# Forward pass of a hybrid attention, retention, state-space and RWKV layer stack

A Trainium2 kernel in Tile, and a series of changes to it. Each change is traced through the code, then its result is given.

The kernel keeps activations as [128, 512] fp32 tiles and forms dense products on TensorE from operands split into a high and a low part, accumulating three matmuls in PSUM per 128-wide block of the contraction. In the `rwkv` phase six head pairs run in order: the generator `prep(i)` builds `SV`, `PR`, `bkt` and `TK` for a pair, `chain(i)` carries the state through eight chunks of 64 tokens, and `fin(i)` normalises and gates the result. The loop over `s` interleaves one step of `chain(i)`, one of `prep(i + 1)`, the memory attention and some dense projections, so yields decide the emission order. Tiles come from tagged rings of SBUF and PSUM slots, and Tile derives the semaphores between engines from the tile accesses. VectorE and ScalarE evacuate PSUM, and DMAs move weights and spilled tiles.

## The inputs

The reference program's inputs, by name, type and shape:

~~~text
x: float32 [1, 512, 1024]
c: float32 [1, 1024]
positions: int32 [1, 512]
norm_g: float32 [2, 1024]
w_ada: float32 [2, 1024, 3072]
b_ada: float32 [2, 3072]
w_in: float32 [2, 1024, 6680]
conv_w: float32 [2, 4, 1536]
conv_b: float32 [2, 1536]
dt_bias: float32 [2, 16]
a_log: float32 [2, 16]
d_skip: float32 [2, 16]
ssd_norm_g: float32 [2, 1024]
b_forget: float32 [2, 8]
w_out: float32 [2, 2048, 1024]
final_g: float32 [1024]
mem_2: float32 [1, 256, 1024]
ffn_pre_norm_2: float32 [2, 1024]
ffn_pre_w_in_2: float32 [2, 1024, 5632]
ffn_pre_w_out_2: float32 [2, 2816, 1024]
mix_norm_2: float32 [2, 1024]
ffn_post_norm_2: float32 [2, 1024]
ffn_post_w_in_2: float32 [2, 1024, 5632]
ffn_post_w_out_2: float32 [2, 2816, 1024]
mem_norm_2: float32 [2, 1024]
mem_w_kv_2: float32 [2, 1024, 512]
mem_q_norm_2: float32 [2, 64]
mem_k_norm_2: float32 [2, 64]
a_w_in_2: float32 [1, 1024, 2816]
a_shift_mu_2: float32 [1, 2560]
a_w0_2: float32 [1, 768]
a_w_up_2: float32 [1, 64, 768]
a_a0_2: float32 [1, 768]
a_a_up_2: float32 [1, 64, 768]
a_g_up_2: float32 [1, 128, 768]
a_kk_scale_2: float32 [1, 768]
a_k_a_2: float32 [1, 768]
a_r_k_2: float32 [1, 12, 64]
a_lnx_g_2: float32 [1, 768]
a_lnx_b_2: float32 [1, 768]
a_w_out_2: float32 [1, 1024, 1024]
b_w_q_2: float32 [1, 1024, 1024]
b_q_norm_2: float32 [1, 64]
b_w_out_2: float32 [1, 512, 1024]
kv_norm_2: float32 [1024]
kv_w_2: float32 [1024, 1536]
kv_k_norm_2: float32 [64]
rel_bias_2: float32 [32, 12]
~~~

## The kernel

This version passes the check below. Parts that the changes do not touch are left out, as marked.

~~~python
import math
from contextlib import ExitStack, contextmanager
from itertools import chain as chain_
import numpy as np
import concourse.bass as bass
import concourse.tile as tile
from concourse import mybir
F32 = mybir.dt.float32
F32R = mybir.dt.float32r
BF16 = mybir.dt.bfloat16
I32 = mybir.dt.int32
AF = mybir.ActivationFunctionType
ALU = mybir.AluOpType
AX = mybir.AxisListType
P = 128
T = 512
NT = T // P
D = 1024
KD = D // P
FF = 2816
KF = FF // P
NEG = -1e30
RW = 768
NRT = RW // P
HD = 64
NW = (4, 2, 2)
NBA, NBB = 11, 9
DP = 2.2
DP2 = 1.0
EO = 3
NF = 4
QF = (1, 2, 2, 2, 2, 2)
NE = 7
MK = 5
NA = 2
KW = 0
MP = 1.5
IP = (0, 0)
PA = (0, 2, 4, 6)
PB = (0, 2, 4, 6)
PC = ()
MM = 0
SP = (1, 0, 1, 0)
PN = ('ffn3', 'rwkv', 'ffn1', 'ffn0')
PS = ('dil', 'rwkv')
HK = 1
MQ = 4
def _t5_bucket(dist):
    max_exact = 16
    d_f = np.maximum(dist, 1).astype(np.float32)
    large = max_exact + (
        np.log(d_f / np.float32(max_exact)) / np.float32(math.log(2048 / max_exact)) * np.float32(16)
    ).astype(np.int32)
    large = np.minimum(large, 31)
    return np.where(dist < max_exact, dist, large)
_CST = [("ident", P), ("caus", P), ("negm", P), ("rwm", P), ("sel", P), ("bd", P), ("freq", 1)]
CST_OFF = {}
_o = 0
for _n, _w in _CST:
    CST_OFF[_n] = (_o, _w)
    _o += _w
CST_W = _o
UW = 896
def _constants():
    f = np.float32
    r = np.arange(P)
    parts = {}
    parts["ident"] = np.eye(P, dtype=f)
    parts["caus"] = (r[None, :] >= r[:, None]).astype(f)
    parts["negm"] = np.where(r[None, :] > r[:, None], f(NEG), f(0.0)).astype(f)
    s, t = (r % 64)[:, None], (r % 64)[None, :]
    parts["rwm"] = np.where(r[None, :] < 64, s < t, s <= t).astype(f)
    sel = np.zeros((P, P), f)
    sel[P - 1, :] = 1.0
    parts["sel"] = sel
    parts["bd"] = ((r[:, None] // 64) == (r[None, :] // 64)).astype(f)
    half = 64
    fr = (f(10000.0) ** (-np.arange(half, dtype=f) / f(half))).astype(f)
    parts["freq"] = np.concatenate([fr, fr])[:, None]
    cst = np.concatenate([parts[n] for n, _ in _CST], axis=1).astype(f)
    dec = np.zeros((P, 4, T), f)
    diff = (np.arange(T)[None, :] - r[:, None]).astype(np.float64)
    for h in range(4):
        lg = float(np.log(np.float32(1.0 - 2.0 ** (-5.0 - h))))
        dec[:, h, :] = np.where(diff >= 0, np.exp(lg * np.maximum(diff, 0.0)) * 128 ** -0.5, 0.0)
    oh = np.zeros((33, UW), f)
    d1 = 127 - np.arange(256)
    for o, d, win, dil in ((0, 255 - np.arange(384), 128, 1), (384, 4 * d1, 512, 4), (640, 4 * d1, 2048, 16)):
        j = o + np.arange(len(d))
        oh[_t5_bucket(np.maximum(d, 0)), j] = 1.0
        oh[32, j] = np.where((d >= 0) & (d <= win) & (d % dil == 0), 0.0, NEG)
    dsel = np.zeros((P, 4, P + 1), f)
# ... lines 93 to 97 left out
_VEC = []
# ... lines 99 to 104 left out
VEC_OFF = {}
# ... lines 106 to 109 left out
VEC_W = _o
def _cols(v):
    return np.asarray(v).reshape(-1, P).T
def _mt(w):
    k, m = w.shape
    return np.ascontiguousarray(w.reshape(k // P, P, m // P, P).transpose(2, 1, 0, 3))
def _tm(w):
    k, n = w.shape
    return np.ascontiguousarray(w.reshape(k // P, P, n).transpose(1, 0, 2))
# ... lines 119 to 194 left out
class Prog:
    def __init__(self, tc, a, out, ctx, upto=99):
        self.tc, self.nc, self.a, self.out, self.upto = tc, tc.nc, a, out, upto
        self.sb = ctx.enter_context(tc.tile_pool(name="sb", bufs=1))
        self.dp = ctx.enter_context(tc.tile_pool(name="dp", bufs=1, space=bass.MemoryType.DRAM))
        self.n = 0
        self.ph = self.pph = None
        self.nt, self.np, self.cur = {}, {}, "G"
    @contextmanager
    def phase(self, name, t, p):
        self.nm = name
        old = self.ph, self.pph, self.nt, self.np, self.cur
        with self.tc.tile_pool(name=name, bufs=1) as self.ph, \
                self.tc.tile_pool(name=name + "_p", bufs=1, space=bass.MemoryType.PSUM) as self.pph:
            self.nt, self.np, self.cur = t, p, "G"
            yield
        self.ph, self.pph, self.nt, self.np, self.cur = old
# ... lines 212 to 222 left out
    def name(self, s):
        self.n += 1
        return f"{s}_{self.n}"
    def own(self, s, shape=None, bufs=1, tag=None, dt=F32):
        return self.ph.tile(shape or [P, T], dt, name=self.name(s), tag=tag or s, bufs=bufs)
    def xsp(self, s="xs", dt=F32, shape=None):
        return self.sb.tile(shape or [P, T], dt, name=self.name(s), tag="xs", bufs=16)
    def xr(self, s="X", dt=F32, shape=None):
        return self.sb.tile(shape or [P, T], dt, name=self.name(s), tag="xr", bufs=KD)
    def tmp(self, s="t", dt=F32, shape=None):
        c = self.cur
        if isinstance(self.nt[c], str):
            c = self.nt[c]
        return self.own(s, shape, self.nt[c], "t" + c, dt)
    def small(self, s, shape, bufs=2, dt=F32):
        return self.sb.tile(shape, dt, name=self.name(s), tag=s, bufs=bufs)
    def keep(self, s, shape, dt=F32):
        return self.sb.tile(shape, dt, name=s, tag=s, bufs=1)
    def ps(self):
        self.np["n"] = n = self.np.get("n", 0) + 1
        return self.pw(self.np.get("dense", ("ps",))[n % len(self.np.get("dense", ("ps",)))])
    def pw(self, tag=None):
        tag = tag or "p" + self.cur
        if isinstance(self.np[tag], str):
            tag = self.np[tag]
        return self.pph.tile([P, T], F32, name=self.name(tag), tag=tag, bufs=self.np[tag])
    def tt(self, o, x, y, op):
        self.nc.vector.tensor_tensor(o, x, y, op=op)
    def mul(self, o, x, y):
        self.tt(o, x, y, ALU.mult)
    def add(self, o, x, y):
        self.tt(o, x, y, ALU.add)
    def sub(self, o, x, y):
        self.tt(o, x, y, ALU.subtract)
    def ts(self, o, x, s1, op0, s2=None, op1=None):
        if op1 is None:
            self.nc.vector.tensor_scalar(o, x, s1, None, op0=op0)
        else:
            self.nc.vector.tensor_scalar(o, x, s1, s2, op0=op0, op1=op1)
    def stt(self, o, x, s, y, op0, op1):
        self.nc.vector.scalar_tensor_tensor(o, x, s, y, op0=op0, op1=op1)
    def ptt(self, o, x, y, op):
        self.nc.gpsimd.tensor_tensor(o, x, y, op=op)
    def act(self, o, x, f, bias=None, scale=None, accum=None):
        kw = {}
        if bias is not None:
            kw["bias"] = bias
        if scale is not None:
            kw["scale"] = scale
        if accum is not None:
            kw["accum_out"] = accum
        self.last = self.nc.scalar.activation(o, x, f, **kw)
    def copy(self, o, x):
        self.nc.scalar.copy(o, x)
    def vcopy(self, o, x):
        self.nc.vector.tensor_copy(o, x)
    def mm(self, o, l, r, start=True, stop=True):
        self.last = self.nc.tensor.matmul(o, l, r, start=start, stop=stop)
    def tr(self, o, x):
        n = x.shape[0]
        self.nc.tensor.transpose(o, x, self.ident[0:n, 0:n])
    def mm3(self, o, wh, wl, xh, xl, start, stop):
        self.mm(o, wh, xh, start, False)
        self.mm(o, wh, xl, False, False)
        self.mm(o, wl, xh, False, stop)
    def vec(self, n, i=0, w=1):
        o = VEC_OFF[n][0] + i
        return self.vecs[:, o:o + w]
    def cst(self, n):
        o, w = CST_OFF[n]
        return self.csts[:, o:o + w]
    def wsplit(self, src):
        n, m = src.shape[1], src.shape[2]
        raw = self.sb.tile([P, n, m], F32, name=self.name("raw"), tag="raw", bufs=NW[0])
        self.nc.sync.dma_start(raw, src)
        hi = self.sb.tile([P, n, m], F32R, name=self.name("whi"), tag="whi", bufs=NW[1])
        self.copy(hi, raw)
        lo = self.sb.tile([P, n, m], F32R, name=self.name("wlo"), tag="wlo", bufs=NW[2])
        self.sub(lo, raw, hi.bitcast(F32))
        return hi, lo
    def split(self, hi, lo, x, g=None, pool=False):
        if g is None:
            self.copy(hi, x)
            if pool:
                self.ptt(lo, x, hi.bitcast(F32), ALU.subtract)
            else:
                self.sub(lo, x, hi.bitcast(F32))
        else:
            self.act(hi, x, AF.Copy, scale=g)
            self.stt(lo, x, g, hi.bitcast(F32), ALU.mult, ALU.subtract)
    def newx(self):
        return [(self.xsp("xh", F32R), self.xsp("xl", F32R)) for _ in range(KD)]
    def fms(self, w, xs, ps, start=True, stop=True):
        w, pre = w if isinstance(w, tuple) else (w, None)
        nk = w.shape[1]
        for c in range(0, nk, 8):
            n = min(8, nk - c)
            wh, wl = pre or self.wsplit(w[:, c:c + n])
            for k in range(n):
                h, l = xs[c + k]
                self.mm3(ps[:, 0:h.shape[-1]], wh[:, k], wl[:, k], h, l, start and c + k == 0, stop and c + k == nk - 1)
                yield
    def fm(self, w, xs, ps=None, start=True, stop=True):
        if ps is None:
            ps = self.ps()
        for _ in self.fms(w, xs, ps, start, stop):
            pass
        return ps
    def tok(self, x, out, strided=False):
        nt = x.shape[-1] // P
        pt = self.pw()
        for c in range(nt):
            self.tr(pt[:, c * P:(c + 1) * P], x[:, c::nt] if strided else x[:, c * P:(c + 1) * P])
        self.copy(out, pt[:, 0:nt * P].rearrange("p (c x) -> p c x", c=nt))
    def rsqrt(self, x, shape):
# ... lines 338 to 358 left out
    def stat(self, k, final=False):
        if k == 0:
            self.acc = self.small("acc", [P, T], 1)
        self.sumsq(self.acc, self.X[k], k == 0, None, self.nm in PS)
        if final:
            if k == 0:
                self.accf = self.xsp("accf")
            self.sumsq(self.accf, self.X[k], k == 0, self.vec("final", k), self.nm in PS)
    def norm_rb(self):
        self.rb = self.bcast(self.rstd_tok(self.acc, self.col_d, 1e-6))
# ... lines 369 to 381 left out
    def rstd_tok(self, acc, col, eps):
        nt = acc.shape[-1] // P
        ps = self.pw()
        for c in range(nt):
            self.mm(ps[:, c:c + 1], acc[:, c * P:(c + 1) * P], col)
        ms = self.small("ms", [P, NT], 2)
        self.ts(ms[:, 0:nt], ps[:, 0:nt], eps, ALU.add)
        return self.rsqrt(ms[:, 0:nt], [P, nt])
    def bcast_ps(self, tok):
        nt = tok.shape[-1]
        ps = self.pw()
        for c in range(nt):
            self.tr(ps[:, c * P:(c + 1) * P], tok[:, c:c + 1].to_broadcast([P, P]))
        return ps[:, 0:nt * P]
    def bcast(self, tok, out=None):
        ps = self.bcast_ps(tok)
        if out is None:
            out = self.small("rb", [P, T], 1)
        o = out[:, 0:ps.shape[-1]]
        self.copy(o, ps)
        return o
    def head_rstd(self, sqs, eps, nt, floor=None):
        n = len(sqs)
        ps = self.pw()
        for i, s in enumerate(sqs):
            for c in range(nt):
                o = (c * n + i) * 2
# ... lines 409 to 414 left out
    def head_bcast(self, y, tag=None):
        nt = y.shape[1]
        ps = self.pw(tag)
        yb = self.tmp("yb", shape=[P, nt, 2, HD])
        self.copy(yb, y.unsqueeze(3).to_broadcast([P, nt, 2, HD]))
        for c in range(nt):
            self.tr(ps[:, c * P:(c + 1) * P], yb[:, c].rearrange("p h x -> p (h x)"))
        return ps
    def setup(self):
# ... lines 424 to 431 left out
        self.onesd = self.keep("onesd", [P, 8])
        for i, v in enumerate((1.0 / D, 4.0 / D, 4.0 / P, 1.0, 0.5 * math.pi, 0.0)):
            nc.vector.memset(self.onesd[:, i:i + 1], v)
        self.col_d, self.col_4d, self.col_4p, self.col_1, self.col_pi2 = (self.onesd[:, i:i + 1] for i in range(5))
# ... lines 436 to 443 left out
        self.xd = self.dp.tile([KD, P, T], F32, name="xd", tag="xd")
        self.mkvd = [[self.dp.tile([P, 2, 256], F32, name=f"{n}{l}", tag=f"{n}{l}") for n in ("mkd", "mvd")] for l in range(2)]
# ... lines 446 to 482 left out
    def memload(self, l, pool):
        self.mk, self.mv = (pool.tile([P, 2, 256], F32, name=f"{n}{l}", tag=n) for n in ("mkT", "mv"))
        for t, d in zip((self.mk, self.mv), self.mkvd[l]):
            self.nc.sync.dma_start(t, d)
# ... lines 487 to 512 left out
    def silu2(self, out, ps):
        th = self.tmp("th")
        self.act(th, ps, AF.Tanh, scale=0.5)
        self.stt(out, th, 1.0, ps, ALU.add, ALU.mult)
    def modulation(self, l):
# ... lines 518 to 523 left out
        for part in ((2,) if l == 0 else (1, 0, 2)):
            acc = self.own("macc", [P, 1024])
            for k in range(KD):
                w = self.sb.tile([P, 1024], F32, name=self.name("wad"), tag="raw", bufs=NW[0])
# ... lines 528 to 588 left out
    def mixer(self, l, xold, hook):
        nc, a = self.nc, self.a
        X = self.X
        rest = []
        W = [a[f"wdt{l}"]] + [a[f"win{l}"][m] for m in range(52)]
# ... lines 594 to 606 left out
        shift, gs = self.mod[l][0:2]
        for k, x in enumerate(X):
            if l == 0:
                if k % 2 == 0 and k:
                    next(g)
                self.act(x, x, AF.Copy, scale=gs[:, k:k + 1])
                self.ptt(x, x, rb, ALU.mult)
            else:
                self.stt(x, x, gs[:, k:k + 1], rb, ALU.mult, ALU.mult)
        for k, (h, lo) in enumerate(xs):
            if l == 0 and k % 2 == 0:
                next(g)
                if k == KW:
# ... lines 620 to 638 left out
        def attn():
            for i in range(4):
                yield from self.fox(l, i, W, xs)
            if l == 0:
                self.rope()
            for h in range(4):
                yield from self.retention(l, h, W, xs)
# ... lines 646 to 649 left out
        WO = a[f"wout{l}"]
# ... lines 651 to 662 left out
        ms = []
        for k, x in enumerate(self.fmix + self.rmix):
            h = self.own("mh", bufs=NBA, tag="bA", dt=F32R)
            lo = self.own("ml", bufs=NBB, tag="bB", dt=F32R)
# ... lines 667 to 678 left out
    def ssd(self, l, W, xs):
# ... lines 680 to 702 left out
        for c in range(NT):
            self.tr(pt[:, c * n:(c + 1) * n], xx[:, c * P:(c + 1) * P])
        x = pt[:, 0:NT * n]
        e, z, L = (self.tmp(s, shape=[P, NT * n]) for s in "ezL")
# ... lines 707 to 735 left out
        for c in range(NT):
            self.tr(pr[0:n, c * P:(c + 1) * P], adt[:, c, 0:n])
        self.copy(xx, pr[0:n])
        self.drow = drow = self.dp.tile([n, T], F32, name=f"drow{l}", tag=f"drow{l}")
# ... lines 740 to 745 left out
        self.act(el, plv, AF.Exp)
        self.sub(wd, plv, acum)
        self.act(wd, wd, AF.Exp)
        yield
        acc2 = self.own("acc2")
        for g in range(2):
# ... lines 752 to 764 left out
            for i in range(4):
# ... lines 766 to 768 left out
                for c in range(NT):
                    self.tr(px[:, c * P:(c + 1) * P], xst[:, c * P:(c + 1) * P])
                pv = px.rearrange("p (c h x) -> p c h x", c=NT, h=2)
                h0 = 8 * g + 2 * i
# ... lines 773 to 776 left out
            S = [None]
# ... lines 778 to 794 left out
            for i in range(4):
# ... lines 796 to 799 left out
                for hh in range(2):
# ... lines 801 to 805 left out
                    M = self.tmp("M", shape=[P, NT, P])
                    self.sub(M, ab.rearrange("p (c x) -> p c x", c=NT), acum[:, :, h:h + 1].to_broadcast([P, NT, P]))
                    self.act(M, M, AF.Relu, scale=-1.0)
                    self.act(M, M, AF.Exp, scale=-1.0)
# ... lines 810 to 822 left out
                self.mul(y, y, sz)
                self.sumsq(acc2, y, g == 0 and i == 0)
                self.ssdy.append(y)
                yield
        self.rb2 = self.bcast(self.rstd_tok(acc2, self.col_d, 4e-6), self.own("rb2"))
    def fox(self, l, i, W, xs):
# ... lines 829 to 833 left out
        yield
        pk = self.fm(W[25 + i], xs)
        fk = bB("fk")
        self.copy(fk, pk)
        yield
        fv = bB("fv", [P, NT, P])
# ... lines 840 to 875 left out
        for j in range(NT):
            o = []
            for hh in range(2):
                pT = self.pw()
                for qb in range(j, NT):
                    f = off[qb] + j * P
                    self.tr(pT[:, qb * P:(qb + 1) * P], Ps[hh][:, f:f + P])
                t = bB("PT")
                (self.copy if hh else self.vcopy)(t[:, j * P:T], pT[:, j * P:T])
# ... lines 885 to 892 left out
    def rot(self, ps, o):
        t = self.tmp("rt")
        self.copy(t[0:HD], ps[HD:P])
        self.copy(t[HD:P], ps[0:HD])
        self.mul(o, ps, self.cos)
        self.mul(t, t, self.sin)
        self.add(o, o, t)
# ... lines 900 to 939 left out
    def norm_gain(self, g):
        xs = self.newx()
        for k in range(KD):
            self.split(*xs[k], self.X[k], g(k))
        return xs
    def xold(self, m):
        self.X[m] = self.xr()
        self.nc.sync.dma_start(self.X[m], self.xd[m])
    def norm_whole(self, g):
        self.norm_rb()
        xs = self.newx()
        for k in range(KD):
            t = self.tmp("h")
            self.stt(t, self.X[k], self.vec(g, k), self.rb, ALU.mult, ALU.mult)
            self.split(*xs[k], t, pool=k % 8 in PA)
        return xs
    def ffn(self, l, nm, first=False, spill=False, final=False, stat=True, hook=None):
# ... lines 957 to 968 left out
        for half in range(2):
            hs = []
            for m in range(half * KF // 2, (half + 1) * KF // 2):
                p0 = self.fm(W1[m], xs)
# ... lines 973 to 978 left out
                self.mul(up, up, gt)
                hh, hl = (self.own("hs", bufs=26, tag="hs", dt=F32R) for _ in range(2))
                self.split(hh, hl, up)
                hs.append((hh, hl))
            if first and half == 0:
                r1 = self.bcast(self.r1t, self.own("r1"))
                for k in range(KD):
                    self.stt(X[k], X[k], self.vec("final", k), r1, ALU.mult, ALU.mult)
            for m in range(KD):
                if half and hook and m == HK:
                    next(hook)
                ps = self.fm(W2[m][:, half * KF // 2:(half + 1) * KF // 2], hs)
                self.stt(X[m], ps, 0.25, X[m], ALU.mult, ALU.add)
                if half and not final:
                    self.stat(m)
                if half and spill:
                    self.nc.sync.dma_start(self.xd[m], X[m])
                if half and final:
                    self.nc.sync.dma_start(self.out[:, m], X[m])
    def memattn(self, qt, alloc, out):
# ... lines 999 to 1007 left out
        for i in range(2):
            rl = self.own("mrl", [P, NT, 2], 2)
            PT = [None, None]
            for hh in range(2):
# ... lines 1012 to 1030 left out
                for kb in range(2):
                    pT = self.pw()
                    for qb in range(NT):
                        self.tr(pT[:, qb * P:(qb + 1) * P], Ps[qb // 2][:, qb % 2, kb * P:(kb + 1) * P])
                    (self.copy if kb else self.vcopy)(PT[hh][kb], pT)
                yield
# ... lines 1037 to 1048 left out
    def shifts(self, m, o):
        ps = self.ps()
        yield from self.fms(self.a["awin"][m], self.xs, ps)
        self.act(o, ps, AF.Copy, scale=self.mu1[:, m:m + 1])
        self.stt(o[:, 1:T], ps[:, 0:T - 1], self.vec("mu", m), o[:, 1:T], ALU.mult, ALU.add)
    def shifted(self, m, o):
        for _ in self.shifts(m, o):
            pass
        return o
    def loras(self):
        self.mu1 = self.mp.tile([P, 20], F32, name="mu1", tag="mu1")
        self.ts(self.mu1, self.vec("mu", 0, 20), -1.0, ALU.mult, 1.0, ALU.add)
        self.lo = lo = self.shifted(0, self.xr("lo"))
        self.act(lo[0:HD], lo[0:HD], AF.Tanh)
        self.gl = gl = self.shifted(1, self.mp.tile([P, T], F32, name="gl", tag="gl"))
        self.act(gl, gl, AF.Tanh, scale=0.5)
        self.ts(gl, gl, 0.5, ALU.mult, 0.5, ALU.add)
    def rwkv(self):
# ... lines 1067 to 1070 left out
        W = a["awin"]
        NCH = T // HD
        CE = -0.5 * math.exp(-0.5)
        NU = 12 * NCH
        cv = lambda t: t.rearrange("p (c x) -> p c x", c=NCH)
        hs = [slice(0, HD), slice(HD, P)]
        scan = self.xr("scan")
        nc.sync.dma_start(scan, a["scan"])
# ... lines 1079 to 1087 left out
        lo, gl, shifted = self.lo, self.gl, self.shifted
        K, BK, KR, ECs, VT, qm = {}, [], [], [], [], []
        ascr = self.dp.tile([12, NCH, HD, HD], F32, name="ascr", tag="ascr")
        def keyproj(i0, i1):
            for i in range(i0, i1):
                K[i] = self.tmp("k")
                yield from self.shifts(2 + i, K[i])
        def keys(i0, i1):
            for i in range(i0, i1):
# ... lines 1097 to 1117 left out
                G = self.tmp("G")
# ... lines 1119 to 1125 left out
                bk = self.own("bk", [P, NCH, 2, HD], 7)
                kr = self.own("kr", [P, NCH, 2, HD], NRT)
                ec = self.own("ec", [P, NCH], NRT)
                self.act(ec, cv(G)[:, :, HD - 1], AF.Exp)
                ECs.append(ec)
# ... lines 1131 to 1136 left out
                BK.append(bk)
                KR.append(kr)
                for hh in range(2):
                    pA = self.pw()
                    for c in range(NCH):
                        self.mm(pA[0:HD, c * HD:(c + 1) * HD], bk[hs[hh], c, 0], kr[hs[hh], c, 0])
                    At = self.tmp("At", shape=[P, NCH, HD])
                    self.mul(At[0:HD], cv(pA[0:HD]), self.cst("rwm")[0:HD, 0:HD].unsqueeze(1).to_broadcast([HD, NCH, HD]))
                    nc.sync.dma_start(ascr[2 * i + hh].rearrange("c s t -> s c t"), At[0:HD])
                yield
        def memq():
            for i in range(2):
                ps = self.ps()
                yield from self.fms(W[20 + i], xs, ps)
                q = self.xr("qm")
                self.copy(q, ps)
                qm.append(q)
        def rvs(z):
            for y, i in z:
                if y == "r":
                    r_ = self.tmp("r")
                    yield from self.shifts(8 + i, r_)
                    self.mul(KR[i][:, :, 1], KR[i][:, :, 1], cv(r_))
                else:
                    v = self.xr("v")
                    yield from self.shifts(14 + i, v)
                    VT.append(v)
        tscr = self.dp.tile([2, 2, NU, 32, 32], F32, name="tscr", tag="tscr")
# ... lines 1165 to 1186 left out
        ts_ = tscr.rearrange("z k (b h c) s t -> z k b h c s t", b=2, c=NCH)
        st = [dict() for _ in range(NRT)]
        def prep(i):
            d, vt = st[i], VT[i]
            d["SV"] = SV = self.own("SV", [P, NCH, P], 6, "t4")
            pv = self.pw()
            for c in range(NT):
                self.mm(pv[:, c * P:(c + 1) * P], vt[:, c * P:(c + 1) * P], cen)
            pvv = pv.rearrange("p (c x) -> p c x", c=NT)
            sv4 = SV.rearrange("p (c two) x -> p c two x", two=2)
            self.copy(sv4[HD:P, :, 0], pvv[0:HD])
            self.vcopy(sv4[HD:P, :, 1], pvv[HD:P])
            rr = self.tmp("rr")
            self.stt(cv(rr), KR[i][:, :, 1], self.vec("rk", i), BK[i][:, :, 1], ALU.mult, ALU.mult)
            pbo = self.pw()
            self.mm(pbo, self.cst("bd"), rr)
            self.mul(vt, vt, pbo)
            self.act(vt, vt, AF.Identity, bias=self.vec("lnb", i))
            yield
            d["bkt"] = bkt = self.own("bk", [P, NCH, P], 7)
            for c4 in range(2):
                pb = self.pw()
                for c in range(4):
                    self.tr(pb[:, c * P:(c + 1) * P], BK[i][:, 4 * c4 + c].rearrange("p a b -> p (a b)"))
                (self.copy if c4 else self.vcopy)(bkt[:, 4 * c4:4 * c4 + 4], pb.rearrange("p (c x) -> p c x", c=4))
            yield
            big = self.own("PR", [P, 2, NCH, HD], 6, "t4")
            d["PR"] = PR = [big[:, hh] for hh in range(2)]
            PA = [self.tmp("PA", shape=[P, NCH, HD]) for _ in range(2)]
            d["TT"] = TT = self.own("TT", [P, NCH, HD], 2)
            T1s = self.tmp("T1", shape=[P, 2, NCH, 32])
            Xs = self.tmp("Xs", shape=[P, NCH, 32])
            a0 = [slice(0, 32), slice(64, 96)]
            a1 = [slice(32, 64), slice(96, 128)]
            for hh in range(2):
                z, h = i // 3, 2 * (i % 3) + hh
                nc.gpsimd.memset(TT[a1[hh], :, 0:32], 0.0)
                nc.sync.dma_start(TT[a0[hh], :, 0:32], ts_[z, 1, 0, h].rearrange("c s t -> s c t"))
                nc.sync.dma_start(TT[a1[hh], :, 32:64], ts_[z, 1, 1, h].rearrange("c s t -> s c t"))
                nc.sync.dma_start(T1s[0:32, hh], ts_[z, 0, 0, h].rearrange("c t s -> t c s"))
                for c4 in range(2):
                    pm = self.pw()
                    for c in range(4):
                        cc = 4 * c4 + c
                        self.mm(pm[:, c * P:(c + 1) * P], BK[i][hs[hh], cc].rearrange("p a b -> p (a b)"),
                                KR[i][hs[hh], cc].rearrange("p a b -> p (a b)"))
                    pmv = pm.rearrange("p (c x) -> p c x", c=4)
                    for t, z in ((PA, slice(0, HD)), (PR, slice(HD, P))):
                        self.mul(t[hh][:, 4 * c4:4 * c4 + 4], pmv[:, :, z],
                                 self.cst("rwm")[:, z].unsqueeze(1).to_broadcast([P, 4, HD]))
                yield
            pX, pY = self.pw(), self.pw()
            for hh in range(2):
                for c in range(NCH):
                    self.mm(pX[a1[hh], c * 32:c * 32 + 32], PA[hh][0:32, c, 32:64], T1s[0:32, hh, c])
                self.copy(Xs[a1[hh]], pX[a1[hh], 0:256].rearrange("p (c x) -> p c x", c=NCH))
                for c in range(NCH):
                    self.mm(pY[a0[hh], c * 32:c * 32 + 32], Xs[a1[hh], c], TT[a1[hh], c, 32:64])
                self.act(TT[a0[hh], :, 32:64], pY[a0[hh], 0:256].rearrange("p (c x) -> p c x", c=NCH), AF.Copy, scale=-1.0)
            if SP[0]:
                yield
            pbv = self.pw()
            for c in range(NCH):
                for hh in range(2):
                    self.mm(pbv[hs[hh], c * HD:(c + 1) * HD], PA[hh][HD:P, c], SV[HD:P, c, hs[hh]])
            BV = self.tmp("BV")
            self.copy(BV, pbv)
            if SP[1]:
                yield
            kt = self.tmp("kt", shape=[P, NCH, HD])
            for c4 in range(2):
                pk = self.pw()
                for c in range(4):
                    self.tr(pk[0:HD, c * P:(c + 1) * P], KR[i][:, 4 * c4 + c, 0])
                v = pk[0:HD].rearrange("p (c x) -> p c x", c=4)
                self.copy(kt[0:HD, 4 * c4:4 * c4 + 4], v[:, :, 0:HD])
                self.vcopy(kt[HD:P, 4 * c4:4 * c4 + 4], v[:, :, HD:P])
            if SP[2]:
                yield
            pu = self.pw()
            for c in range(NCH):
                for r in hs:
                    self.mm(pu[r, c * HD:(c + 1) * HD], TT[r, c], BV[r, c * HD:(c + 1) * HD])
            for r in hs:
                self.act(SV[0:HD, :, r], cv(pu[r]), AF.Copy, scale=-1.0)
            if SP[3]:
                yield
            pg = self.pw()
            for c in range(NCH):
                for r in hs:
                    self.mm(pg[r, c * HD:(c + 1) * HD], kt[r, c], TT[r, c])
            d["TK"] = TK = self.own("TK", bufs=2)
            self.copy(TK, pg)
            yield
        def chain(i):
            d = st[i]
            SV, TK, PR, bkt = d["SV"], d["TK"], d["PR"], d["bkt"]
            d["py"] = py = self.pw("py")
            S = None
            for c in range(NCH):
                if S is not None:
                    p2 = self.pw()
                    for r in hs:
                        self.mm(p2[r, 0:HD], TK[r, c * HD:(c + 1) * HD], S[r])
                    d["last"] = self.last
                    for r in hs:
                        self.sub(SV[0:HD, c, r], SV[0:HD, c, r], p2[r, 0:HD])
                Sn = None
                if c < NCH - 1:
                    p3 = self.pw()
                    for r in hs:
                        self.mm(p3[r, 0:HD], bkt[:, c, r], SV[:, c, r])
                    if S is None:
                        d["last"] = self.last
                    e = ECs[i][:, c:c + 1]
                    Sn = self.own("Sn", [P, HD], 8)
                    if S is None:
                        self.ts(Sn, p3[:, 0:HD], e, ALU.mult)
                    else:
                        Se = self.own("Se", [P, HD], 4)
                        self.act(Se, S, AF.Copy, scale=e)
                        self.stt(Sn, p3[:, 0:HD], e, Se, ALU.mult, ALU.add)
                for hh, r in enumerate(hs):
                    o = py[r, c * HD:(c + 1) * HD]
                    if S is not None:
                        self.mm(o, S[r], KR[i][r, c, 1], True, False)
                    self.mm(o, SV[:, c, r], PR[hh][:, c], S is None, True)
                S = Sn
                yield
        def fin(i):
            py, vt = st[i]["py"], VT[i]
            y, sq = self.tmp("y"), self.tmp("sq")
            self.copy(y, py)
            self.act(sq, y, AF.Square)
            rt = self.head_rstd([sq], 64e-5, NT)
            pg = self.pw()
            gup = self.own("gup", [P, P], 2, "wup")
            nc.sync.dma_start(gup, a["gup"][:, i * P:(i + 1) * P])
            self.mm(pg, gup, gl)
            gg = self.tmp("gg")
            self.copy(gg, pg)
            pb = self.head_bcast(rt[:, :, 0])
            self.mul(y, y, pb)
            self.stt(y, y, self.vec("lng", i), vt, ALU.mult, ALU.add)
            self.mul(y, y, gg)
            m = self.own("kr", [P, 2, T], NRT, "kr", F32R)
            self.split(m[:, 0], m[:, 1], y)
            mix[i if i < 4 else i + 2] = (m[:, 0], m[:, 1])
        def memout():
            i = 4
            for z in self.memattn(qm, lambda s, dt: self.own(s, [P, T], 7, "bk", dt), mmix):
                while mmix and i < 6:
                    mix[i] = mmix.pop(0)
                    i += 1
                yield
            while mmix:
                mix[i] = mmix.pop(0)
                i += 1
        def wouts(m, k0, k1):
            if self.X[m] is None:
                self.xold(m)
            ps = self.ps()
            yield from self.fms(a["awout"][m][:, k0:k1], mix[k0:k1], ps)
            self.add(self.X[m], self.X[m], ps)
        def dense():
            yield from memq()
            yield from rvs([(y, i) for i in range(2, 6) for y in "rv"])
            while mix[5] is None:
                yield
            for m in range(NE):
                yield from wouts(m, 0, 6)
        self.X = [None] * KD
        mix, mmix = [None] * KD, []
        preps = [prep(i) for i in range(NRT)]
        mem, fill = memout(), dense()
        def key(i):
            yield from keyproj(i, i + 1)
            yield from keys(i, i + 1)
        def first():
            yield from key(3)
            yield from rvs([("r", 0), ("v", 0)])
            yield from key(4)
            for y in "rv":
                next(preps[0])
                yield from rvs([(y, 1)])
            yield from key(5)
            for _ in range(8 * NF):
                next(fill)
                yield
        for i in range(3):
            for _ in key(i):
                pass
        self.weave(("A", inverse(0), 8, 1.0), ("A", first(), 59 + 8 * NF, 1.0))
        self.np["dense"] = ("ps",)
        self.cur = "B"
        for _ in preps[0]:
            pass
        i2 = inverse(1)
        for i in range(NRT):
            cg = chain(i)
            while i + 1 < NRT and len(VT) < i + 2 or i > 1 and len(qm) < 2:
                next(fill)
            for s in range(NCH):
                self.cur = "A"
                next(cg)
                self.cur = "B"
                if i + 1 < NRT:
                    next(preps[i + 1], None)
                if s == 1 and i:
                    fin(i - 1)
                if i == 0:
                    next(i2)
                if 1 < i < 5:
                    if s in (1, 2, 4, 5, 7):
                        next(mem, None)
                    if i == 4 and s == 3:
                        for _ in mem:
                            pass
                with self.tc.issue_after(st[i]["last"].ins):
                    for _ in range(QF[i]):
                        next(fill, None)
        fin(NRT - 1)
        for _ in fill:
            pass
        self.cur = "G"
        for m in range(KD):
            for _ in wouts(m, 6 if m < NE else 0, 8):
                pass
            self.stat(m)
    def sharedkv(self):
        a = self.a
        xs = self.norm_gain(lambda k: self.vec("kvg", k))
        self.norm_rb()
        rb = self.rb
        gk = self.small("gk", [P, 1])
        self.stt(gk, self.vec("kvk"), 0.125, self.vec("bq"), ALU.mult, ALU.mult)
        self.dk, self.dv = [], []
        def keys(m):
            k = self.kvp.tile([P, T], F32, name=f"dk{m}", tag=f"dk{m}", bufs=1)
            self.mul(k, self.fm(a["kvkw"][m], xs), rb)
            sq = self.tmp("sq")
            self.act(sq, k, AF.Square)
            self.dk.append(k)
            return self.head_rstd([sq], 1e-6, NT)
        def values(m):
            vt = self.tmp("vt")
            self.mul(vt, self.fm(a["kvvw"][m], xs), rb)
            v = self.kvp.tile([P, NT, P], F32, name=f"dv{m}", tag=f"dv{m}", bufs=1)
            self.tok(vt, v, m > 1)
            self.dv.append(v)
        for m in range(6):
            y = keys(m)
            values(m)
            pb = self.head_bcast(y[:, :, 0])
            self.stt(self.dk[m], self.dk[m], gk, pb, ALU.mult, ALU.mult)
    def biasrows(self):
# ... lines 1443 to 1446 left out
        self.bscr = self.dp.tile([4, UW], F32, name="bscr", tag="bscr")
        for g, (o, w) in enumerate(((0, 384), (384, 256), (640, 256))):
            oh, ub = self.tmp("oh", shape=[33, w]), self.tmp("ub", shape=[4, w])
            nc.sync.dma_start(oh, a["oh"][:, o:o + w])
            pu = self.pw()
            self.mm(pu[0:4, 0:w], rel[:, 4 * g:4 * g + 4], oh)
            self.copy(ub, pu[0:4, 0:w])
            nc.sync.dma_start(self.bscr[:, o:o + w], ub)
    def biastile(self, h, rev):
        ht, bt = self.tmp("ht"), self.own("bias", [P, T], 4)
        row = self.bscr[h]
        for o, w, c in ((0, 256, 0), (384, P, 256), (640, P, 384)):
            self.nc.sync.dma_start(ht[:, c:c + w], bass.AP(row.tensor, row.offset + o, [[1, P], [1, w]]))
        ps = self.pw()
        self.mm(ps, rev, ht)
        self.copy(bt, ps)
        return bt
    def dilpair(self, i, q, out, sel):
# ... lines 1465 to 1472 left out
        y = self.head_rstd(sqs, 1e-6, NT)
        for g, t in enumerate(qs):
            self.mul(t, t, self.head_bcast(y[:, :, g]))
        yield
        sA, sB = self.own("dsA", [P, 3, 2, NT], 2), self.own("dsB", [P, 3, 2, NT], 2)
        L = []
        for hh in range(2):
            r = slice(hh * HD, hh * HD + HD)
            LA, LB = self.own("LA", [P, NT, 256], 4), self.own("LB", [P, NT, 256], 4)
            for z in range(2):
# ... lines 1483 to 1492 left out
                for c in range(2):
                    cc = 2 * z + c
                    for g in (1, 2):
                        self.mm(pS[:, c * 256 + (g - 1) * P:c * 256 + g * P], qs[g][r, cc::4], ks[g][r, cc::4])
                    nc.vector.tensor_tensor_reduce(LB[:, cc], pS[:, c * 256:c * 256 + 256], bias[hh][:, 256:512], 1.0, -3e38,
                                                   op0=ALU.add, op1=ALU.max, accum_out=sB[:, 0, hh, cc:cc + 1])
                yield
            for s, t in ((sA, LA), (sB, LB)):
                self.ts(s[:, 2, hh], s[:, 0, hh], -1.0, ALU.mult)
                for c in range(NT):
                    v = t[:, c, 0:P] if t is LA and c == 0 else t[:, c]
                    self.act(v, v, AF.Exp, bias=s[:, 2, hh, c:c + 1], accum=s[:, 1, hh, c:c + 1])
            L.append((LA, LB))
# ... lines 1506 to 1519 left out
        self.tt(den, m, fA[:, 0], ALU.max)
        self.sub(ea, fA[:, 0], den)
        self.sub(eb, m, den)
        self.act(w[:, 2:4], w[:, 2:4], AF.Exp)
        self.mul(m, ea, fA[:, 1])
# ... lines 1525 to 1532 left out
        for part, blks in ((0, blkA), (1, blkB)):
            for z in (blks[0:4], blks[4:]):
                PT = []
                for hh in range(2):
                    pT = self.pw()
                    t = L[hh][part]
                    for n, (c, k) in enumerate(z):
                        o = (0 if k == max(0, c - 1) else P) if part == 0 else (k - 1) * P
                        self.tr(pT[:, n * P:(n + 1) * P], t[:, c, o:o + P])
                    pt = self.own("dPT", bufs=5)
                    w_ = len(z) * P
                    (self.copy if hh else self.vcopy)(pt[:, 0:w_], pT[:, 0:w_])
                    PT.append(pt)
                for n, (c, k) in enumerate(z):
                    for hh in range(2):
                        r = slice(hh * HD, hh * HD + HD)
# ... lines 1549 to 1565 left out
    def dilq(self, ms):
        for m in ms:
            self.dq[m] = t = self.xr("dq")
            self.mul(t, self.fm(self.a["bwq"][m], self.xs), self.rb)
            yield
# ... lines 1571 to 1575 left out
        def wout(m, ks):
            k0 = ks[0]
            ps = self.fm(a["bwout"][m][:, k0:k0 + len(ks)], [([mix[0]] + mmix + [mix.get(1)])[k] for k in ks])
            self.add(self.X[m], self.X[m], ps)
        def second():
            yield from self.dilq((1, 3, 5))
            yield from self.dilpair(1, q, mix, sel)
        def rest():
            yield from self.dilq((6, 7))
            yield from self.memattn([q[6], q[7]], lambda s, dt: self.xsp(s, dt), mmix)
            while 0 not in mix:
                yield
            for m in range(KD):
                self.xold(m)
            for m in range(EO):
                wout(m, [0, 1, 2])
                yield
# ... lines 1593 to 1597 left out
    def run(self):
# ... lines 1599 to 1608 left out
            def mem(s, dt=F32):
                tag, bufs = ("mx", 8) if s == "memh" else ("tA", 5) if s == "mem" else ("tB", 5)
                return self.own(s, [P, 2, 256], bufs, tag, dt)
# ... lines 1612 to 1615 left out
        if u > 5:
            with self.tc.tile_pool(name="mkv0", bufs=1) as self.mp:
# ... lines 1618 to 1632 left out
        if u > 7:
            with self.tc.tile_pool(name="kv", bufs=1) as self.kvp:
# ... lines 1635 to 1658 left out
def _c2(c1):
    v = np.float32(2 * math.pi - c1)
    i = int(np.array(v).view(np.int32)) & ~0xFFF
    return float(np.array(i, np.int32).view(np.float32))
def body(tc, a, out, upto=99):
    with ExitStack() as ctx:
        Prog(tc, a, out, ctx, upto).run()
def kernel(**inputs):
# ... lines 1667 to 1670 left out
    for name, arr in prep(inputs).items():
        arr = np.ascontiguousarray(arr)
        arrays[f"in_{name}"] = arr
        aps[name] = nc.dram_tensor(f"in_{name}", arr.shape, mybir.dt.from_np(arr.dtype), kind="ExternalInput").ap()
    out = nc.dram_tensor("out_0", (P, KD, T), F32, kind="ExternalOutput").ap()
# ... lines 1676 to 1681 left out
~~~

## The check

Each version is built for the chip and then run in the instruction-level simulator with its race detector on. The run must end, and the outputs must be finite and agree with the reference within bounds. A version can fail by a data race (a PSUM bank conflict among them), a semaphore race, a deadlock, NaN or inf, wrong values, a read of memory that it has not written, or a refusal by the build. The simulator fills memory that was never written with NaN and refuses most reads of bytes that still belong to an earlier tile. Tile gives a tile its slot at its first write; tiles of one tag take their slots in the order in which the code first writes them, while other ready work may be reordered; a deadlock over slots is found when the kernel is built.

## Change 1, to the kernel above

~~~diff
--- before.py
+++ after.py
@@ -1251,13 +1251,15 @@
                     self.mm(pbv[hs[hh], c * HD:(c + 1) * HD], PA[hh][HD:P, c], SV[HD:P, c, hs[hh]])
             BV = self.tmp("BV")
             self.copy(BV, pbv)
-            if SP[1]:
-                yield
+            yield
             kt = self.tmp("kt", shape=[P, NCH, HD])
             for c4 in range(2):
-                pk = self.pw()
+                pk, pu = self.pw(), self.pw()
                 for c in range(4):
-                    self.tr(pk[0:HD, c * P:(c + 1) * P], KR[i][:, 4 * c4 + c, 0])
+                    cc = 4 * c4 + c
+                    self.tr(pk[0:HD, c * P:(c + 1) * P], KR[i][:, cc, 0])
+                    for hh in range(2):
+                        self.mm(pu[0:HD, c * P + hh * HD:c * P + hh * HD + HD], TT[hs[hh], cc], BV[hs[hh], cc * HD:(cc + 1) * HD])
                 v = pk[0:HD].rearrange("p (c x) -> p c x", c=4)
                 self.copy(kt[0:HD, 4 * c4:4 * c4 + 4], v[:, :, 0:HD])
                 self.vcopy(kt[HD:P, 4 * c4:4 * c4 + 4], v[:, :, HD:P])
~~~

In `prep`, the change makes the yield after `BV` unconditional and adds, inside the `kt` loop, matmuls of `TT` and `BV` into a second PSUM tile per pass, keeping the later `pu` code. Two things are to be checked: whether products contracting over different halves `hs[hh]` never write one bank of `pu[0:HD]` at once, and whether eight `next` calls still carry `prep` past the copy into `TK`.

The added `self.mm` takes `TT[hs[hh], cc]` as its stationary operand and `BV[hs[hh], cc * HD:(cc + 1) * HD]` as its moving one. With `hh` = 0 they start at SBUF partition 0, with `hh` = 1 at partition 64, so the two products use different row tiles. Both outputs lie in `pu[0:HD]`, quadrants 0 and 1. A [P, T] fp32 tile is 512 × 4 = 2048 bytes, one bank, so only the columns differ. The two are consecutive TensorE instructions, and the second reads nothing that the first writes, so nothing makes the second wait for the first. The Trainium skill's page "PSUM — Partial Sum Buffer" says that different row tiles cannot access one bank at the same time and reports error 1004 from four fp32 columns per matmul; these write 64. The first place breaks.

`prep` yields twice before the `for hh` loop, twice in it, then at `SP[0]`, after `BV`, at `SP[2]` and after `TK`. The eighth `next` passes `self.copy(TK, pg)`, so that count holds, but the write collision in `pu` remains.

Verdict: it fails with a data race.

Result: the version failed with a data race.

~~~text
PsumBankConflict: PSUM bank conflict (core 0): PE WRITE(pB_2592_12774) and the earlier PE WRITE(pB_2592_12774) both use PSUM bank 6, partitions 0-31, and nothing orders them: the earlier instruction is PE instruction #6826 and engine PE is only synchronized with PE instructions through #6821. PSUM collision: two Tensor Engine matmuls from different row tiles (stationary operands at SBUF partitions 0 and 64, tiling mode 64x64) write the same PSUM bank quadrant (partitions 0-63 and 0-63) without ordering. The PE array runs different row tiles of one tiling mode concurrently; on trn2 this is NRT error 1004 (PSUM_COLLISION) at 4 or more fp32 columns per matmul and silently wrong sums at 1-2 columns. Order the two with a semaphore wait, or put them on different banks. (neuron-cc's scheduler fences such pairs, in a pass concourse does not run; Tile serializes the accesses to each PSUM bank.)
[cut]
~~~

## Change 2, to the kernel above

~~~diff
--- before.py
+++ after.py
@@ -1243,8 +1243,6 @@
                 for c in range(NCH):
                     self.mm(pY[a0[hh], c * 32:c * 32 + 32], Xs[a1[hh], c], TT[a1[hh], c, 32:64])
                 self.act(TT[a0[hh], :, 32:64], pY[a0[hh], 0:256].rearrange("p (c x) -> p c x", c=NCH), AF.Copy, scale=-1.0)
-            if SP[0]:
-                yield
             pbv = self.pw()
             for c in range(NCH):
                 for hh in range(2):
@@ -1261,16 +1259,12 @@
                 v = pk[0:HD].rearrange("p (c x) -> p c x", c=4)
                 self.copy(kt[0:HD, 4 * c4:4 * c4 + 4], v[:, :, 0:HD])
                 self.vcopy(kt[HD:P, 4 * c4:4 * c4 + 4], v[:, :, HD:P])
-            if SP[2]:
-                yield
             pu = self.pw()
             for c in range(NCH):
                 for r in hs:
                     self.mm(pu[r, c * HD:(c + 1) * HD], TT[r, c], BV[r, c * HD:(c + 1) * HD])
             for r in hs:
                 self.act(SV[0:HD, :, r], cv(pu[r]), AF.Copy, scale=-1.0)
-            if SP[3]:
-                yield
             pg = self.pw()
             for c in range(NCH):
                 for r in hs:
~~~

The change removes the optional yields governed by `SP[0]`, `SP[2]` and `SP[3]`, so the later part of `prep` is emitted in one step. Two things are to be checked: whether the slots behind `tmp` and `pw` can be granted in the new emission order, and whether `TK`, `SV` and `PR` written earlier for the next pair leave those the current `chain` still reads intact.

`prep` now yields twice before the `for hh` loop, twice in it and once after `TK`; `SP[1]` is 0. The fifth `next`, at `s` = 4, emits everything from `pX, pY` to `self.copy(TK, pg)`. Inside it `PA` is last read by the matmuls into `pbv`, `BV` by those into `pu`, and `kt` by those into `pg`. `pX` and `pY` are open together; `pbv`, each `pk`, `pu` and `pg` are emptied before the next is written. The largest `tmp` demand is still two `PA`, `T1s` and `Xs`, and no foreign work falls between the first write and the last read of `Xs`, `BV` or `kt`. The slots can be granted.

`TK` has `bufs=2`. Pair i + 1 writes its tile at `s` = 4 in the slot of pair i - 1, whose last `p2` matmul belongs to the finished `chain(i - 1)`. `SV` and `PR` draw on six `t4` slots, two per pair, and are first written at `s` = 0 and `s` = 2, steps that keep their place. `chain` reads through `d = st[i]`, so its own tiles stay intact.

Verdict: it passes the check.

Result: the version passed the check.

## Change 3, to the kernel above

~~~diff
--- before.py
+++ after.py
@@ -1286,11 +1286,10 @@
             for c in range(NCH):
                 if S is not None:
                     p2 = self.pw()
-                    for r in hs:
-                        self.mm(p2[r, 0:HD], TK[r, c * HD:(c + 1) * HD], S[r])
+                    for hh, r in enumerate(hs):
+                        self.mm(p2[0:HD, hh * HD:hh * HD + HD], TK[r, c * HD:(c + 1) * HD], S[r])
                     d["last"] = self.last
-                    for r in hs:
-                        self.sub(SV[0:HD, c, r], SV[0:HD, c, r], p2[r, 0:HD])
+                    self.sub(SV[0:HD, c], SV[0:HD, c], p2[0:HD, 0:P])
                 Sn = None
                 if c < NCH - 1:
                     p3 = self.pw()
~~~

In `chain`, the change places the two `TK` by `S` products side by side in columns of `p2[0:HD]` and replaces two subtractions by one over `SV[0:HD, c]`. Two things are to be checked: whether the columns of `p2[0:HD, 0:P]` match those of `SV[0:HD, c]`, and whether the two matmuls, reading different partition halves `r`, never write one bank and quadrant of `p2` at once.

`hs` holds `slice(0, HD)` and `slice(HD, P)`. Product `hh` lands in columns `hh * HD:hh * HD + HD` of `p2`, and `SV[0:HD, c, r]` for the same `r` is that same block of 64 within 128. Both sides of the single subtraction have 64 partitions and 128 columns, so the columns match. Each matmul has `start=True` and nothing accumulates on either, so clearing the written bits of the bank harms no sum.

`TK[r, c * HD:(c + 1) * HD]` and `S[r]` start at SBUF partition 0 for the first matmul and at 64 for the second, which puts them in different row tiles. Both write `p2[0:HD]`, so both land in quadrants 0 and 1 of the one bank that `p2` fills. They are issued back to back on TensorE, the second uses no result of the first, and no wait separates them. The Trainium skill's page "PSUM — Partial Sum Buffer" gives error 1004 for such writes of four or more fp32 columns; each here has 64. From `c` = 1, where `S` exists, the two matmuls race for the bank.

Verdict: it fails with a data race.

Result: the version failed with a data race.

~~~text
PsumBankConflict: PSUM bank conflict (core 0): PE WRITE(pA_2614_12878) and the earlier PE WRITE(pA_2614_12878) both use PSUM bank 1, partitions 0-31, and nothing orders them: the earlier instruction is PE instruction #6874 and engine PE is only synchronized with PE instructions through #6863. PSUM collision: two Tensor Engine matmuls from different row tiles (stationary operands at SBUF partitions 0 and 64, tiling mode 64x64) write the same PSUM bank quadrant (partitions 0-63 and 0-63) without ordering. The PE array runs different row tiles of one tiling mode concurrently; on trn2 this is NRT error 1004 (PSUM_COLLISION) at 4 or more fp32 columns per matmul and silently wrong sums at 1-2 columns. Order the two with a semaphore wait, or put them on different banks. (neuron-cc's scheduler fences such pairs, in a pass concourse does not run; Tile serializes the accesses to each PSUM bank.)
[cut]
~~~

## Change 4, on top of change 2

~~~diff
--- before.py
+++ after.py
@@ -40,7 +40,6 @@
 PB = (0, 2, 4, 6)
 PC = ()
 MM = 0
-SP = (1, 0, 1, 0)
 PN = ('ffn3', 'rwkv', 'ffn1', 'ffn0')
 PS = ('dil', 'rwkv')
 HK = 1
@@ -1249,8 +1248,7 @@
                     self.mm(pbv[hs[hh], c * HD:(c + 1) * HD], PA[hh][HD:P, c], SV[HD:P, c, hs[hh]])
             BV = self.tmp("BV")
             self.copy(BV, pbv)
-            if SP[1]:
-                yield
+            yield
             kt = self.tmp("kt", shape=[P, NCH, HD])
             for c4 in range(2):
                 pk = self.pw()
@@ -1384,7 +1382,7 @@
                 self.cur = "A"
                 next(cg)
                 self.cur = "B"
-                if i + 1 < NRT:
+                if s < 6 and i + 1 < NRT:
                     next(preps[i + 1], None)
                 if s == 1 and i:
                     fin(i - 1)
~~~

The change deletes `SP`, makes the yield after the copy into `BV` unconditional, and advances `preps[i + 1]` only in steps with `s < 6`. Two things are to be checked: whether six `next` calls carry `prep` past the copy into `TK` before `chain(i + 1)` starts, and whether `BV` and the `PA` tiles hold valid slots across work emitted at the new yield.

`prep` yields twice before the `for hh` loop, twice in it, once after `self.copy(BV, pbv)` and once after `self.copy(TK, pg)`: six in all. The guard `s < 6` gives six `next` calls, `s` = 0 to 5, and the sixth runs to the last yield, past the copy into `TK`. `chain(i + 1)` gets its first `next` in the following pass over `i` and reads `TK` only from `c` = 1. Pair 0 is drained by `for _ in preps[0]`. The first place holds.

At the new yield the `pbv` matmuls, the last readers of `PA[hh][HD:P, c]`, are already emitted, as are the last reads of `T1s` and `Xs`; `pbv` has been copied out. So `prep` carries one `tmp` tile, `BV`, and no `pw` tile over the gap. The ring has at least four slots, since `Xs` is first written while both `PA` and `T1s` still have reads ahead. The kernel above carries both `PA` tiles over the same gap, from `s` = 4 to `s` = 5, at its `SP[0]` yield and passes; one is less. `BV` keeps its slot until the `pu` matmuls read it at `s` = 5.

Verdict: it passes the check.

Result: the version passed the check.

## Change 5, on top of change 4

~~~diff
--- before.py
+++ after.py
@@ -28,9 +28,9 @@
 DP = 2.2
 DP2 = 1.0
 EO = 3
-NF = 4
-QF = (1, 2, 2, 2, 2, 2)
-NE = 7
+NF = 3
+QF = (1, 2, 2, 2, 1, 3)
+NE = 6
 MK = 5
 NA = 2
 KW = 0
~~~

The change lowers `NF` to 3 and `NE` to 6 and alters the last two entries of `QF`, moving dense work to later points in `rwkv`. Two things are to be checked: whether `VT`, `qm` and the scaled `KR` are emitted before `prep` and `memout` use them, and whether every `X[m]` receives all eight `mix` entries once with an `xr` slot available.

`dense` emits `memq`, then for each pair from 2 to 5 the scaling of `KR` by `r` and after it `VT.append(v)`. Each projection yields eight times, so `qm` is full at `next` 17 and pairs 2 to 5 are appended at 33, 49, 65 and 81. `first` issues 24 and `QF[0]` 8, making 32; the `while` on `len(VT) < i + 2` before `chain(1)` adds one. The next three `QF` entries, 16 calls each, reach 49, 65 and 81, each before the pair's `prep`. `mem` starts at `i` = 2, with both `qm` present.

For `m` < 6, `dense` adds entries 0 to 5 and the last loop 6 and 7; `m` = 6 and 7 get all eight there, and `for _ in fill` drains first. `dense` meets `while mix[5] is None` later than in the version it starts from, while `mem` and `fin` keep their steps. The `xr` ring has eight slots: during `chain(5)` at most six `X` tiles stand beside two `v`. `X[6]` and `X[7]` come after `fin(NRT - 1)` has read the last `v`.

Verdict: it passes the check.

Result: the version passed the check.

## Change 6, to the kernel above

~~~diff
--- before.py
+++ after.py
@@ -1251,8 +1251,7 @@
                     self.mm(pbv[hs[hh], c * HD:(c + 1) * HD], PA[hh][HD:P, c], SV[HD:P, c, hs[hh]])
             BV = self.tmp("BV")
             self.copy(BV, pbv)
-            if SP[1]:
-                yield
+            yield
             kt = self.tmp("kt", shape=[P, NCH, HD])
             for c4 in range(2):
                 pk = self.pw()
~~~

The change replaces the conditional yield after the copy into `BV` in `prep` by an unconditional one, leaving the other yields as they are. Two things are to be checked: whether the eight `next` calls made during one `chain` carry `prep` past the copy into `TK`, and whether work emitted between `BV` and `kt` leaves the slots behind `tmp` and `pw` grantable in order.

`SP` is (1, 0, 1, 0). `prep` yields twice before the `for hh` loop, twice in it, at `SP[0]`, after `BV`, at `SP[2]` and after `TK`: eight. The loop over `s` in `range(NCH)` makes eight `next` calls, and the eighth, at `s` = 7, emits `pu`, `pg` and `self.copy(TK, pg)`. `chain(i + 1)` starts only in the next pass over `i` and first reads `TK` at `c` = 1. Pair 0 is drained by `for _ in preps[0]`. The count is exact.

At the new yield `pbv` is copied out and `PA` has had its last read, so `BV` is the only `tmp` tile that `prep` carries over the gap at `s` = 5. At `s` = 6 `prep` emits `kt`, both `pk` tiles are copied out, and `BV` and `kt` cross one gap in which no `mem` step falls, since 6 is not in `(1, 2, 4, 5, 7)`. The ring has at least four slots, because `Xs` is first written while both `PA` and `T1s` have reads to come; the second yield of the `for hh` loop already carries three, and the kernel above carries `BV` and `kt` together over the gap at `s` = 5, where a `mem` step can fall. No `pw` tile is held, so the slots stay grantable.

Verdict: it passes the check.

Result: the version passed the check.
